# A change to a kernel

A Trainium2 kernel in raw Bass. Each change is traced through the code before it is run; then its result is given, and at the end why.

## The inputs

From the reference program:

~~~python
D_MODEL = 1024
BATCH = 1
SEQ = 256
DEPTH = 2
D_FF = 2816
FFN_HALF = 0.5
DN_HEAD_DIM = 128
DN_HEADS = D_MODEL // 128
DN_WIDTH = DN_HEADS * DN_HEAD_DIM
DN_CONV = 4
DN_CHUNK = 64
SB_HEAD_DIM = 128
SB_HEADS = D_MODEL // 128
SB_WIDTH = SB_HEADS * SB_HEAD_DIM
SB_BLOCK = 128
IN_SIZES = (3 * DN_WIDTH, DN_WIDTH, DN_HEADS, DN_HEADS, SB_WIDTH, SB_WIDTH, SB_WIDTH, D_MODEL, D_MODEL)
N_IN = 4 * DN_WIDTH + 2 * DN_HEADS + 3 * SB_WIDTH + 2 * D_MODEL
RMS_EPS = 1e-6
L2_EPS = 1e-6
CHUNK = 64
Q_BLOCK = 128
HEAD_DIM = 64
NORM_EPS = 1e-6
A_HEADS = 4
A_W = A_HEADS * HEAD_DIM
A_LEFT_CHUNKS = 8
A_MAX_REL = 128
B_HEADS = 4
B_Q_LORA = 256
B_KV_LORA = 128
B_NOPE = 64
B_ROPE = 32
B_V = 64
ROPE_THETA = 10000.0
C_HEADS = 4
C_W = C_HEADS * HEAD_DIM
FORGET_BIAS_MEAN = 3.0
CONV_CH = 256
CONV_K = 31
N_BRANCH = 4
BRANCH_W = 256
D_FF_2 = 4 * D_MODEL
IN_COLS = sum(IN_SPLITS)
_drawn_inputs = setup_inputs
def setup_inputs(seed=0):
    out = dict(first_inputs(seed))
    for name, value in second_inputs(seed + 1).items():
        if name != "x":
            out[name + "_2"] = value
    return out
def setup_inputs(seed=0):
    import zlib
    import numpy as np
    out = dict(_drawn_inputs(seed))
    spreads = {}
    factors = {'b_gate_2': 8.0,
     'rel_bias_2': 3.882,
     'g_q_lat_2': 8.0,
     'g_kv_lat_2': 7.959,
     'b_dw_2': 3.899,
     'g_conv_ln_2': 2.877,
     'b_conv_ln_2': 8.0}
    for name, (base, spread) in spreads.items():
        noise = np.random.default_rng([zlib.crc32(name.encode()), seed]).standard_normal(out[name].shape)
        drawn = base * np.exp(spread * noise) if base else spread * noise
        out[name] = __import__('jax').numpy.asarray(drawn.astype(out[name].dtype))
    for name, factor in factors.items():
        out[name] = (out[name] * factor).astype(out[name].dtype)
    return out
~~~

## The kernel

This version passes the check below. Parts that the changes do not touch are left out, as marked.

~~~python
import math
from contextlib import ExitStack
import concourse.bass as bass
from concourse import mybir
F32 = mybir.dt.float32
F32R = mybir.dt.float32r
I32 = mybir.dt.int32
ALU = mybir.AluOpType
ACT = mybir.ActivationFunctionType
AX = mybir.AxisListType
P = 128
D = 1024
T = 256
TT = T // P
KC = D // P
DEPTH = 2
EPS = 1e-6
UNIT = 2048
# ... lines 19 to 33 left out
GROUPS = HEADS // 2
# ... lines 35 to 41 left out
class Event:
    def __init__(self, sem, per, start=0):
        self.sem, self.per, self.start = sem, per, start
    def __call__(self, layer, step=0):
        return self.sem, layer * self.per + (self.start + step + 1)
    def reused(self, per):
        return Event(self.sem, per, DEPTH * self.per + self.start)
def constants():
# ... lines 50 to 60 left out
    parts["eye"] = np.broadcast_to(np.eye(BLK).reshape(1, -1), (P, BLK * BLK))
# ... lines 62 to 88 left out
def hybrid_stack_kernel(nc, d, out):
    ctx = ExitStack()
    with ctx:
        def sb(name, shape, dt=F32):
            return ctx.enter_context(nc.sbuf_tensor(name, shape, dt))
        def sem(name):
            return ctx.enter_context(nc.semaphore(name))
        bank = [ctx.enter_context(nc.psum_tensor(f"bank{i}", [P, 512], F32)) for i in range(8)]
        room = [KC * WIDE_2, UNIT, UNIT]
        raw1 = sb("raw1", [P, room[1]])
        raw2 = sb("raw2", [P, room[2]])
        pre = [sb(f"pre{i}", [P, 2, T + 3]) for i in range(2)]
        const_cols = sb("const_cols", [P, 4])
        sumsq = sb("sumsq", [P, 4])
        dt_bias = sb("dt_bias", [P, DEPTH * HEADS])
        a_log = sb("a_log", [P, DEPTH * HEADS])
        b_forget = sb("b_forget", [P, DEPTH * 4])
        xhi = sb("xhi", [P, KC, T], F32R)
        xlo = sb("xlo", [P, KC, T], F32R)
        yhi = sb("yhi", [P, KC, T], F32R)
        ylo = sb("ylo", [P, KC, T], F32R)
        x = sb("x", [P, TT, D])
        gate_bias = sb("gate_bias", [P, DEPTH * 32])
        lnv = sb("lnv", [P, TT])
# ... lines 113 to 124 stand in the diff
        def const(name):
            a, b = CONST_AT[name]
            return table[:, a:b]
        ident, ones, le, ge = const("ident"), const("ones"), const("le"), const("ge")
        eps, one, ln_scale, half_pi = [const_cols[:, i:i + 1] for i in range(4)]
        NV = 104
        cols = sb("cols", [P, NV])
        arena = sb("arena", [P, ARENA])
        dw = sb("dw", [P, DEPTH * 62])
        rotary = sb("rotary", [96, 2 * T])
        rows = arena[:, 4096:4224]
        gate_rows = arena[0:DEPTH * 32, 4608:4736]
        dw_rows = arena[0:DEPTH * 62, 4736:4864]
        ext = arena[0:DEPTH * 4, 4864:5248]
        positions = arena[64:96, 5248:5504].bitcast(I32)
        angle, turns, angle_tmp = [arena[64:96, 5504 + i * 256:5760 + i * 256] for i in range(3)]
        bias_rows = nc.dram_tensor("bias_rows", [DEPTH * 4, 384], F32, kind="Internal")
        def bias_by_row(l):
            return bass.AP(tensor=bias_rows, offset=l * 4 * 384 + 1, ap=[[1, P], [384, 4], [1, T]])
        conv_rows = arena[0:96, 4352:4608].rearrange("p (l n) -> p l n", l=DEPTH)
        small = sb("small", [P, 240])
# ... lines 146 to 204 left out
        for name, per in (("ffn1_norm", 8), ("mix_norm", 8), ("ffn2_norm", 8), ("g_mix_2", 8), ("g_ffn_2", 8),
# ... lines 206 to 208 left out
            at += DEPTH * per
# ... lines 210 to 227 left out
        def unit(r0, u, i=0):
# ... lines 229 to 235 left out
        def split_hi(e, n, size=UNIT):
# ... lines 237 to 239 left out
            e.activation(whi[s][:, 0:size], raw[s][:, 0:size], ACT.Copy).then_inc(hi_done[s], 1)
# ... lines 241 to 382 left out
        def late_lo_dve(e, j, chunks):
            for c in chunks:
                e.wait_ge(xhi_done, j * KC + (c + 1))
                e.scalar_tensor_tensor(xlo[:, c, :], tq[c], late_gain(j, c), xhi[:, c, :].bitcast(F32),
                                       ALU.mult, ALU.subtract).then_inc(xlo_done, 1)
        def late_hi_act(e, j, chunks):
            for c in chunks:
                e.wait_ge(xt_done, j * KC + (c + 1))
                e.activation(xhi[:, c, :], tq[c], ACT.Copy, scale=late_gain(j, c)).then_inc(xhi_done, 1)
# ... lines 392 to 397 left out
        def late_scale_act(e, j):
# ... lines 399 to 402 left out
            e.activation(rstd[:], lnv[:], ACT.Exp, scale=-0.5).then_inc(late_norm, 1)
            e.wait_ge(late_norm, d * 5 + SCALE_READY)
            e.activation(diag[:, 0:P], ident, ACT.Copy, scale=rstd[:, 0:1])
            e.activation(diag[:, P:T], ident, ACT.Copy, scale=rstd[:, 1:2]).then_inc(late_norm, 1)
# ... lines 407 to 410 left out
        def spread_act(e, j):
            e.wait_ge(spread_product, late(j) + 1)
            e.activation(spread, bank[1][:, 0:T], ACT.Copy).then_inc(spread_done, 1)
# ... lines 414 to 445 left out
        def rstd_act(e, j, between=None):
# ... lines 447 to 452 left out
            e.activation(rstd[:, 0:1], lnv[:, 0:1], ACT.Exp, scale=-0.5).then_inc(rstd_done, 1)
# ... lines 454 to 464 left out
            e.activation(rstd[:, 1:2], lnv[:, 1:2], ACT.Exp, scale=-0.5).then_inc(rstd_done, 1)
# ... lines 466 to 469 left out
        def xhi_act(e, j, gain):
            for c in range(KC):
                e.wait_ge(xt_done, j * KC + (c + 1))
                e.activation(xhi[:, c, :], tp[c], ACT.Copy, scale=gain(c)).then_inc(xhi_done, 1)
# ... lines 474 to 481 left out
        def xlo_dve(e, j, gain):
            for c in range(KC):
                e.wait_ge(xhi_done, j * KC + (c + 1))
                e.scalar_tensor_tensor(xlo[:, c, :], tp[c], gain(c), xhi[:, c, :].bitcast(F32),
                                       ALU.mult, ALU.subtract).then_inc(xlo_done, 1)
# ... lines 487 to 520 left out
        def gain_load(e, name, signal):
            a, per = COL[name]
            e.dma_start(rows[a:a + DEPTH * per, :], d[name].rearrange("l (c p) -> (l c) p", p=P)).then_inc(signal, 16)
# ... lines 524 to 593 left out
        def ffn1_act(e, l, r0, u0, j, f):
# ... lines 595 to 607 left out
            def exp_of_gate(i):
# ... lines 609 to 613 left out
                e.activation(eg, eg, ACT.Exp, scale=-1.0).then_inc(gate_act, 1)
                e.wait_ge(gate_act, n * 4 + EXP)
                e.activation(eg, eg, ACT.Ln, bias=one).then_inc(gate_act, 1)
            def sigmoid_of_gate(i):
                n = f * FF1_BLOCKS + i
                e.wait_ge(gate_dve, n * 3 + LOG_SIGMOID)
                e.activation(eg, eg, ACT.Exp).then_inc(gate_act, 1)
            def split_h(i):
# ... lines 622 to 625 left out
                e.activation(hhi[i % 2].rearrange("p c t -> p (c t)"), hbuf, ACT.Copy).then_inc(hhi_done, 1)
# ... lines 627 to 639 left out
        def setup_dve(e):
# ... lines 641 to 656 left out
            e.tensor_copy(ext[:, 257:384], ext[:, 256:257].to_broadcast([DEPTH * 4, 127])).then_inc(angle_step, 1)
# ... lines 658 to 664 left out
        def ffn1_dve(e, l, r0, u0, j, f):
# ... lines 666 to 686 left out
            def log_sigmoid_of_gate(i):
                n = f * FF1_BLOCKS + i
                e.wait_ge(gate_act, n * 4 + LN)
                e.scalar_tensor_tensor(eg, gbuf, 0.0, eg, ALU.min, ALU.subtract).then_inc(gate_dve, 1)
# ... lines 691 to 700 left out
            def split_h(i):
                e.wait_ge(hhi_done, f * FF1_BLOCKS + i + 1)
                e.tensor_tensor(hlo[i % 2].rearrange("p c t -> p (c t)"), hbuf,
                                hhi[i % 2].rearrange("p c t -> p (c t)").bitcast(F32), ALU.subtract).then_inc(hlo_done, 1)
# ... lines 705 to 719 left out
            if l == DEPTH - 1 and u0:
# ... lines 721 to 732 left out
        N1 = len(IN1)
# ... lines 734 to 753 left out
        Ab, Mb, Lb, Ub, Tb = [[dbuf(g, j) for g in range(GROUPS)] for j in range(5)]
        egb = [arena[:, 18464 + g * 256:18464 + (g + 1) * 256].rearrange("p (i n) -> p i n", i=2) for g in range(GROUPS)]
        T_blocks = arena[:, 16384:18432].rearrange("p (b c) -> p b c", c=BLK)
        M_columns = arena[:, 16384:18432].rearrange("p (c b) -> p c b", c=BLK)
        small_l, small_t, small_o = [arena[:, a:a + n] for a, n in ((10240, 256), (10496, 256), (10752, 64))]
        quarter = [p[:, :, 3:3 + T] for p in pre]
        merged = arena[:, 8192:10240].rearrange("p (c t) -> p c t", t=T)
        sgms = [arena[:, a:a + 512].rearrange("p (h t) -> p h t", h=2) for a in (10240, 11264)]
# ... lines 762 to 768 stand in the diff
        V = {n: ev(n, p) for n, p in dict(
            exp_b=1, one_b=1, beta_done=1, a_shift=1, abs_a=1,
            exp_a=1, ln_a=1, softplus_a=1, exp_alog=1, g_done=1, cum_product=1, cum_kept=1, exp_cum=1, ebg_done=1,
            pre_copied=12, tap=48, kept=16, s_abs=16, s_exp=16, s_ln=16, s_min=16, s_sigmoid=16, silu=16,
# ... lines 773 to 779 stand in the diff
            ws_product=4, v_new=4, q_decayed=4, od_product=4, od_squared=4, od_sum=4, od_ln=4, od_r=4, od_norm=4,
            od_gated=4, oa_hi=4, oa_lo=4,
            p_abs=8, p_exp=8, p_ln=8, p_min=8, p_sigmoid=8, p_scaled=8, p_merged=8, m_hi=4, m_lo=4).items()}
        def mix1_unit(r0, u0, n):
            return unit(r0, u0 + n)
        def mix1_sync(e, l, r0, u0):
            w = d["w_in"]
# ... lines 787 to 805 left out
        def b4(i):
            return bank[i][:].rearrange("p (i n) -> p i n", i=4)
# ... lines 808 to 882 left out
        def pair_gate_pe(e, l, r0, u0, n):
            if n == 1:
                e.wait_ge(*V["l_done"](l, place(2)))
# ... lines 886 to 890 left out
        def pair_branch_pe(e, l, r0, u0, n, between=None):
            if n < 2:
                e.wait_ge(*V["l_done"](l, place(2 * n + 1)))
# ... lines 894 to 918 left out
        def silu_log_act(e, l, n):
            m = SILU.index(n)
            if n in CONV:
                e.wait_ge(*V["tap"](l, CONV.index(n) * 4 + 3))
# ... lines 923 to 928 left out
            e.activation(sg[m % 2], sg[m % 2], ACT.Exp, scale=-1.0).then_inc(V["s_exp"].sem, 1)
            e.wait_ge(*V["s_exp"](l, m))
            e.activation(sg[m % 2], sg[m % 2], ACT.Ln, bias=one).then_inc(V["s_ln"].sem, 1)
        def silu_exp_act(e, l, n):
            m = SILU.index(n)
            e.wait_ge(*V["s_min"](l, m))
            e.activation(sg[m % 2], sg[m % 2], ACT.Exp).then_inc(V["s_sigmoid"].sem, 1)
        def silu_min_dve(e, l, n):
            m = SILU.index(n)
            e.wait_ge(*V["s_ln"](l, m))
            e.scalar_tensor_tensor(sg[m % 2], home(n), 0.0, sg[m % 2], ALU.min, ALU.subtract).then_inc(V["s_min"].sem, 1)
# ... lines 940 to 943 left out
        def keep_unit_act(e, l, r0, u0, n):
            kind, g = IN1[n]
            wait_unit(e, r0, u0, n)
            if n in CONV:
                i = CONV.index(n)
                if i >= 2:
                    e.wait_ge(*V["tap"](l, (i - 2) * 4 + 3))
                e.activation(pre[i % 2][:, :, 3:3 + T], b2(n % 2), ACT.Copy).then_inc(V["pre_copied"].sem, 1)
# ... lines 952 to 956 left out
            elif kind == "sv":
                e.activation(sv[:, :, g * 256:(g + 1) * 256], b2(n % 2), ACT.Copy).then_inc(V["kept"].sem, 1)
            else:
                e.activation(home(n), mix1_bank(n)[:], ACT.Copy).then_inc(V["kept"].sem, 1)
        def mix1_act(e, l, r0, u0, j):
            split_hi(e, unit(r0, u0))
            norm_act(e, j, lambda c: col("mix_norm", l, c), unit(r0, u0 + 1))
            for n in range(N1 + TAIL):
# ... lines 965 to 993 left out
                if n - 4 in NORM:
# ... lines 995 to 1003 left out
                    e.activation(rr[m % 2], rr[m % 2], ACT.Exp, scale=-0.5, bias=bias).then_inc(V["rnorm"].sem, 1)
# ... lines 1005 to 1024 left out
        def merged_hi_act(e, l, r0, u0, g):
            e.wait_ge(*V["p_merged"](l, 4 + g))
            wait_unit(e, r0, u0, 42)
            e.activation(xhi[:, 2 * g:2 * g + 2, :], merged[:, 2 * g:2 * g + 2, :], ACT.Copy).then_inc(V["m_hi"].sem, 1)
        def merged_lo_dve(e, l, g):
            e.wait_ge(*V["m_hi"](l, g))
            e.tensor_tensor(xlo[:, 2 * g:2 * g + 2, :], merged[:, 2 * g:2 * g + 2, :],
                            xhi[:, 2 * g:2 * g + 2, :].bitcast(F32), ALU.subtract).then_inc(V["m_lo"].sem, 1)
# ... lines 1033 to 1036 left out
        def pair_gate_act(e, l, r0, u0, n):
            sgm = gate_home(n)
            wait_unit(e, r0, u0, N1 + 2 * n)
            if n < 2:
                e.wait_ge(*V["tap"](l, (len(CONV) - 1) * 4 + 3))
# ... lines 1042 to 1045 left out
            e.activation(sgm, sgm, ACT.Exp, scale=-1.0).then_inc(V["p_exp"].sem, 1)
            e.wait_ge(*V["p_exp"](l, n))
            e.activation(sgm, sgm, ACT.Ln, bias=one).then_inc(V["p_ln"].sem, 1)
        def pair_sigmoid_act(e, l, n):
            e.wait_ge(*V["p_min"](l, n))
            e.activation(gate_home(n), gate_home(n), ACT.Exp).then_inc(V["p_sigmoid"].sem, 1)
        def oa_act(e, l, r0, u0):
            wait_unit(e, r0, u0, N1 + 7)
            for g in range(GROUPS):
                e.wait_ge(*V["od_gated"](l, g))
                e.activation(yhi[:, 2 * g:2 * g + 2, :], qT[:, 2 * g:2 * g + 2, :], ACT.Copy).then_inc(V["oa_hi"].sem, 1)
        def mix1_dve(e, l, r0, u0, j):
            xlo_dve(e, j, lambda c: col("mix_norm", l, c))
            split_lo(e, unit(r0, u0 + 1))
            for n in range(N1 + TAIL):
# ... lines 1061 to 1087 left out
                if n in CONV:
# ... lines 1089 to 1094 left out
                    for tap in (3, 2, 1, 0):
                        if tap == 0 and head_at(n, 0) is not None:
                            stick_softplus_dve(e, l, head_at(n, 0))
                        for b in range(2):
                            o = HOME[k][:, 2 * g + b, :]
                            w = conv_w[:, bass.ds(l * 96 + (tap * 24 + k * 8 + 2 * g + b), 1)]
                            src = pre[i % 2][:, b, tap:tap + T]
                            if tap == 3:
                                ins = e.tensor_scalar(o, src, w, None, ALU.mult)
                            else:
                                if b == 0:
# ... lines 1106 to 1113 stand in the diff
            for n in range(2, PAIRS):
                for i in (0, 1):
                    m = N1 + 2 * n + i + 2
                    last = n == PAIRS - 1 and i == 1
                    if last:
                        merged_lo_dve(e, l, 0)
                    if N1 + 7 <= m < U_MIX1 and not last:
                        split_lo(e, unit(r0, u0 + m))
                    if i == 0:
                        pair_min_dve(e, l, n)
                    else:
                        pair_scaled_dve(e, l, r0, u0, n)
                if n == 3:
                    for g in range(GROUPS):
                        e.wait_ge(*V["oa_hi"](l, g))
                        e.tensor_tensor(ylo[:, 2 * g:2 * g + 2, :], qT[:, 2 * g:2 * g + 2, :],
                                        yhi[:, 2 * g:2 * g + 2, :].bitcast(F32), ALU.subtract).then_inc(V["oa_lo"].sem, 1)
# ... lines 1131 to 1138 left out
        def pair_min_dve(e, l, n):
            e.wait_ge(*V["p_ln"](l, n))
            e.scalar_tensor_tensor(gate_home(n), halves_of(gate_bank(n)), 0.0, gate_home(n), ALU.min, ALU.subtract)\
             .then_inc(V["p_min"].sem, 1)
        def pair_scaled_dve(e, l, r0, u0, n):
            g = n % 4
            e.wait_ge(*V["p_sigmoid"](l, n))
            wait_unit(e, r0, u0, N1 + 2 * n + 1)
            mg = merged[:, 2 * g:2 * g + 2, :]
            if n < 4:
                e.tensor_tensor(quarter[n] if n < 2 else mg, gate_home(n), halves_of(branch_out_bank(n)), ALU.mult)\
                 .then_inc(V["p_scaled"].sem, 1)
                e.wait_ge(*V["p_scaled"](l, n))
                e.sem_inc(V["p_merged"].sem)
            else:
                e.wait_ge(*V["p_merged"](l, n - 1))
                e.tensor_tensor(ytmp, gate_home(n), halves_of(branch_out_bank(n)), ALU.mult).then_inc(V["p_scaled"].sem, 1)
                e.wait_ge(*V["p_scaled"](l, n))
                e.tensor_tensor(mg, quarter[g] if g < 2 else mg, ytmp, ALU.add).then_inc(V["p_merged"].sem, 1)
# ... lines 1158 to 1163 left out
        def small_act_1(e, l):
            e.wait_ge(*V["kept"](l, PLAIN.index(BA_AT)))
            e.activation(th(bt), b_of(ba), ACT.Exp, scale=-1.0).then_inc(V["exp_b"].sem, 1)
# ... lines 1167 to 1169 left out
            e.activation(bt[:, 16:32], bt[:, 16:32], ACT.Exp, scale=-1.0).then_inc(V["exp_a"].sem, 1)
            e.wait_ge(*V["exp_a"](l))
            e.activation(bt[:, 16:32], bt[:, 16:32], ACT.Ln, bias=one).then_inc(V["ln_a"].sem, 1)
            e.activation(gg[:, 16:24], a_log[:, bass.ds(l * HEADS, HEADS)], ACT.Exp).then_inc(V["exp_alog"].sem, 1)
# ... lines 1174 to 1191 left out
        def small_act_2(e, l):
            e.wait_ge(*V["cum_product"](l))
            e.activation(cum[:, 0:16], bank[7][:, 0:16], ACT.Copy).then_inc(V["cum_kept"].sem, 1)
            e.wait_ge(*V["cum_kept"](l))
            e.activation(cum[:, 16:32], cum[:, 0:16], ACT.Exp).then_inc(V["exp_cum"].sem, 1)
        def small_dve_2(e, l):
            e.wait_ge(*V["exp_cum"](l))
            e.tensor_tensor(ebg[:, 0:16], cum[:, 16:32], beta[:, 0:16], ALU.mult).then_inc(V["ebg_done"].sem, 1)
# ... lines 1200 to 1236 left out
        def stick_softplus_act(e, l, h):
# ... lines 1238 to 1243 left out
            e.activation(sp, sp, ACT.Exp, scale=-1.0).then_inc(V["z_exp"].sem, 1)
            e.wait_ge(*V["z_exp"](l, h))
            e.activation(sp, sp, ACT.Ln, bias=one).then_inc(V["z_ln"].sem, 1)
        def stick_weights_act(e, l, g):
# ... lines 1248 to 1251 left out
            e.activation(w, z, ACT.Exp).then_inc(V["w_exp"].sem, 1)
        def stick_keep_act(e, l, g):
            e.wait_ge(*V["o_product"](l, g))
            e.activation(yhi[:, g, :], bank[6 + g % 2][:, 0:256], ACT.Copy).then_inc(V["o_hi"].sem, 1)
# ... lines 1256 to 1259 left out
        def stick_minus_dve(e, l, g):
            z, sp, w = att[g % 2]
            e.wait_ge(*V["r_product"](l, g))
            e.tensor_tensor(z, z, bank[4 + g % 2][:, 0:384], ALU.subtract).then_inc(V["z_minus"].sem, 1)
        def stick_keep_dve(e, l, g):
            e.wait_ge(*V["o_hi"](l, g))
            e.tensor_tensor(ylo[:, g, :], bank[6 + g % 2][:, 0:256], yhi[:, g, :].bitcast(F32), ALU.subtract)\
# ... lines 1267 to 1269 left out
        def tile_col(a, g, i):
            c = (i % 2) * 8 + 2 * g + i // 2
            return a[:, c:c + 1]
# ... lines 1273 to 1275 left out
        def kk_pe(e, g):
            for i in range(4):
                h, t = 2 * g + i // 2, i % 2 * P
                mm = e.matmul(b4(4 + g)[:, i, :], kT[:, h, t:t + P], kT[:, h, t:t + P], start=True, stop=True)
            mm.then_inc(V["kk"].sem, 1)
# ... lines 1281 to 1283 left out
        def mix1_delta_pe(e, l, r0, u0):
            e.wait_ge(*V["o_lo"](l, HEADS - 1))
            e.wait_ge(*V["cum_kept"](l))
            for g in range(GROUPS):
                if g < 2:
                    e.wait_ge(*V["pre_copied"](l, len(CONV) - 2 + g))
                for i in range(4):
                    mm = e.transpose(b4(g)[:, i, :], tile_col(cum, g, i).to_broadcast([P, P]), ident)
                mm.then_inc(V["g_rows"].sem, 1)
            pair_gate_pe(e, l, r0, u0, 0)
            e.wait_ge(*V["normed"](l, len(NORM) - 1))
            for g in KK_ORDER[:3]:
                kk_pe(e, g)
            for g in range(GROUPS):
                if g == GROUPS - 1:
                    def last_keys():
                        e.wait_ge(*V["p_min"](l, 0))
# ... lines 1301 to 1307 stand in the diff
                mm.then_inc(V["qk"].sem, 1)
            e.wait_ge(*V["m_ready"](l, GROUPS - 1))
            e.wait_ge(*V["attn_done"](l, 0))
            for c in range(BLK):
                mm = e.matmul(bank[0][:, c * BLK:(c + 1) * BLK], M_columns[:, c, :], const("row_of"), start=True, stop=True)
            mm.then_inc(V["gathered"].sem, 1)
            pair_gate_pe(e, l, r0, u0, 1)
            pair_branch_pe(e, l, r0, u0, 1)
            for b in range(4):
# ... lines 1317 to 1319 left out
                else:
                    e.wait_ge(*V["l_compact"](l))
                for i in range(4):
                    mm = e.transpose(b4(b)[:, i, :], Ub[b][:, i, :], ident)
# ... lines 1324 to 1326 left out
            for g in range(GROUPS):
                for i in range(4):
                    mm = e.transpose(b4(g)[:, i, :], Tb[g][:, i, :], ident)
                mm.then_inc(V["tu_product"].sem, 1)
            for s in range(LOW, LEVELS):
                last = s == LEVELS - 1
                for g in range(GROUPS):
                    e.wait_ge(*V["tu_done"](l, (s - LOW) * 4 + g))
                    for i in range(4):
                        if last:
                            mm = e.matmul(b4(g)[0:64, i, 64:P], Lb[g][:, i, 0:64], Ub[g][:, i, 64:P], start=True, stop=True)
                        else:
                            mm = e.matmul(b4(g)[:, i, :], Lb[g][:, i, :], Ub[g][:, i, :], start=True, stop=True)
                    mm.then_inc(V["m_product"].sem, 1)
                for g in range(GROUPS):
# ... lines 1342 to 1344 left out
                    for i in range(4):
                        if last:
                            mm = e.matmul(b4(g)[0:64, i, 0:64], Tb[g][:, i, 0:64], Mb[g][:, i, 64:P], start=True, stop=True)
                        else:
                            mm = e.matmul(halves(b4(g)[:, i, 0:64], s, False), Tb[g][:, i, :],
                                          halves(Mb[g][:, i, :], s, True)[:, :, 1, :], start=True, stop=True)
                    mm.then_inc(V["tu_product"].sem, 1)
                if not last:
                    for g in range(GROUPS):
# ... lines 1354 to 1356 left out
                        for i in range(4):
                            mm = e.transpose(b4(4 + g)[:, i, :], Ub[g][:, i, :], ident)
                        mm.then_inc(V["t_turned"].sem, 1)
            for g in range(GROUPS):
# ... lines 1361 to 1363 left out
                for i in range(4):
                    h, t = 2 * g + i // 2, i % 2 * P
                    e.transpose(b4(g)[:, i, :], kT[:, h, t:t + P], ident)
                    mm = e.transpose(b4(4 + g)[:, i, :], vT[:, h, t:t + P], ident)
                mm.then_inc(V["kv_turned"].sem, 1)
            for g in range(GROUPS):
                e.wait_ge(*V["k_scaled"](l, g))
                e.wait_ge(*V["v_scaled"](l, g))
                for i in range(4):
                    mm = e.matmul(b4(g)[:, i, :], Ub[g][:, i, :], Tb[g][:, i, :], start=True, stop=True)
                for hh in range(2):
                    mm = e.matmul(b4(4 + g)[:, hh, :], Mb[g][:, 2 * hh + 1, :], Ub[g][:, 2 * hh + 1, :], start=True, stop=True)
                mm.then_inc(V["uw_product"].sem, 1)
            for g in range(GROUPS):
                e.wait_ge(*V["u_kept"](l, g))
                e.wait_ge(*V["w_copied"](l, g))
                for hh in range(2):
                    mm = e.matmul(b4(4 + g)[:, 2 + hh, :], vT[:, 2 * g, hh * P:(hh + 1) * P], Lb[g][:, 2 * hh, :],
                                  start=True, stop=True)
                mm.then_inc(V["s_product"].sem, 1)
            for g in range(GROUPS):
                e.wait_ge(*V["s_kept"](l, g))
                for hh in range(2):
                    mm = e.matmul(b4(4 + g)[:, hh, :], kT[:, 2 * g, hh * P:(hh + 1) * P],
                                  kT[:, 2 * g + 1, hh * P:(hh + 1) * P], start=True, stop=True)
                mm.then_inc(V["ws_product"].sem, 1)
            for g in range(GROUPS):
                e.wait_ge(*V["v_new"](l, g))
                e.wait_ge(*V["q_decayed"](l, g))
                for hh in range(2):
                    o = b2(g)[:, hh, :]
                    e.matmul(o[:, 0:P], Lb[g][:, 2 * hh, :], Ab[g][:, 2 * hh, :], start=True, stop=True)
                    e.matmul(o[:, P:T], kT[:, 2 * g + 1, hh * P:(hh + 1) * P], qT[:, 2 * g + hh, P:T], start=True,
                             stop=False)
                    mm = e.matmul(o[:, P:T], vT[:, 2 * g + 1, hh * P:(hh + 1) * P], Ab[g][:, 2 * hh + 1, :],
                                  start=False, stop=True)
                mm.then_inc(V["od_product"].sem, 1)
            for g in range(GROUPS):
                e.wait_ge(*V["od_squared"](l, g))
                e.matmul(bank[4 + g][:], ones, Mb[g].rearrange("p i n -> p (i n)"), start=True, stop=True)\
# ... lines 1404 to 1410 left out
        def mix1_delta_act(e, l, r0, u0):
            for g in range(GROUPS):
                if g == GROUPS - 1:
                    pair_gate_act(e, l, r0, u0, 0)
                e.wait_ge(*V["g_rows"](l, g))
                for hh in range(2):
                    up = e.activation(egb[g][:, hh, :], b4(g)[:, 2 * hh + 1, :], ACT.Exp)
                up.then_inc(V["egb_done"].sem, 1)
                for i in range(4):
                    up = e.activation(Ab[g][:, i, :], b4(g)[:, i, :], ACT.Abs, scale=-1.0, bias=tile_col(cum, g, i))
                up.then_inc(V["x_abs"].sem, 1)
# ... lines 1422 to 1429 stand in the diff
            split_hi(e, unit(r0, u0 + N1 + 3))
            silu_exp_act(e, l, N1 - 1)
            e.wait_ge(*V["gathered"](l))
            e.activation(small_l, bank[0][:, 0:256], ACT.Copy).then_inc(V["l_compact"].sem, 1)
            split_hi(e, unit(r0, u0 + N1 + 4))
            pair_gate_act(e, l, r0, u0, 1)
            for b in (1, 3):
                e.wait_ge(*V["scattered"](l, b))
                e.activation(T_blocks[:, :, 4 * b:4 * b + 4], b4(b).rearrange("p c k -> p k c"), ACT.Copy)\
                 .then_inc(V["t_kept_s"].sem, 1)
            pair_sigmoid_act(e, l, 1)
            split_hi(e, unit(r0, u0 + N1 + 5))
            split_hi(e, unit(r0, u0 + N1 + 6))
            for k in range(2 * GROUPS):
                e.wait_ge(*V["t_turned"](l, k))
                e.activation(flat(Tb[k % GROUPS]), bank[4 + k % GROUPS][:], ACT.Copy).then_inc(V["t_level"].sem, 1)
            for g in range(GROUPS):
                e.wait_ge(*V["kv_turned"](l, g))
                e.wait_ge(*V["ebg_done"](l))
                for i in range(4):
                    e.activation(Mb[g][:, i, :], b4(g)[:, i, :], ACT.Copy, scale=tile_col(ebg, g, i))
                e.wait_ge(*V["ekd_done"](l, g))
                for hh in range(2):
                    up = e.activation(vT[:, 2 * g, hh * P:(hh + 1) * P], b4(g)[:, 2 * hh, :], ACT.Copy,
                                      scale=ekd[:, 2 * g + hh:2 * g + hh + 1])
                up.then_inc(V["k_scaled"].sem, 1)
            for g in range(GROUPS):
                e.wait_ge(*V["uw_product"](l, g))
                e.activation(kT[:, 2 * g, :], bank[4 + g][:, 0:256], ACT.Copy).then_inc(V["w_copied"].sem, 1)
            for g in range(GROUPS):
                e.wait_ge(*V["s_product"](l, g))
                e.activation(kT[:, 2 * g + 1, :], bank[4 + g][:, 256:512], ACT.Copy).then_inc(V["s_kept"].sem, 1)
            for g in range(GROUPS):
                e.wait_ge(*V["od_product"](l, g))
                e.activation(flat(Mb[g]), bank[g][:], ACT.Square).then_inc(V["od_squared"].sem, 1)
            for g in range(GROUPS):
                e.wait_ge(*V["od_sum"](l, g))
                e.activation(flat(Tb[g]), bank[4 + g][:], ACT.Ln, bias=eps, scale=1.0 / P).then_inc(V["od_ln"].sem, 1)
                e.wait_ge(*V["od_ln"](l, g))
                e.activation(flat(Tb[g]), flat(Tb[g]), ACT.Exp, scale=-0.5).then_inc(V["od_r"].sem, 1)
        def attn_dve(e, l, which):
            for g in which:
                e.wait_ge(*V["a_mask"](l, g))
                e.wait_ge(*V["qk"](l, g))
# ... lines 1474 to 1481 stand in the diff
                o = small_o[:, 0:j * (BLK - 1 - j)].rearrange("p (c r) -> p c r", c=j)
                if j > 1:
                    e.wait_ge(*V["t_step"](l, j - 2))
                e.tensor_tensor(o, L[:, j:j + 1, j + 1:BLK].to_broadcast(shape), Tc[:, 0:j, j:j + 1].to_broadcast(shape),
                                ALU.mult).then_inc(V["t_outer"].sem, 1)
                e.wait_ge(*V["t_outer"](l, j - 1))
                e.tensor_tensor(Tc[:, 0:j, j + 1:BLK], Tc[:, 0:j, j + 1:BLK], o, ALU.subtract).then_inc(V["t_step"].sem, 1)
            e.wait_ge(*V["t_step"](l, BLK - 3))
            e.wait_ge(*V["silu"](l, len(SILU) - 1))
            shape = [P, 4, P // BLK, BLK]
            for b in range(4):
                e.tensor_tensor(flat(Ub[b]).rearrange("p (c k r) -> p c k r", c=4, k=P // BLK),
# ... lines 1494 to 1510 stand in the diff
                for i in range(4):
                    up = e.scalar_tensor_tensor(Lb[g][:, i, :], b4(4 + g)[:, i, :], tile_col(beta, g, i), Mb[g][:, i, :],
                                                ALU.mult, ALU.mult)
                up.then_inc(V["l_done"].sem, 1)
                if g == 2:
                    pair_min_dve(e, l, 0)
            attn_dve(e, l, range(3))
            split_lo(e, unit(r0, u0 + N1 + 2))
            silu_min_dve(e, l, N1 - 1)
# ... lines 1520 to 1531 stand in the diff
            for s in range(LOW, LEVELS):
                last = s == LEVELS - 1
                mask = const(f"level{s}").unsqueeze(1).to_broadcast([P, 4, 64 if last else P])
                for g in range(GROUPS):
                    e.wait_ge(*V["m_product"](l, (s - LOW) * 4 + g))
                    if last:
                        e.tensor_tensor(Mb[g][:, :, 64:P], b4(g)[:, :, 64:P], mask, ALU.mult)\
                         .then_inc(V["w_kept"].sem, 1)
                    else:
                        e.tensor_tensor(Mb[g], b4(g), mask, ALU.mult).then_inc(V["w_kept"].sem, 1)
                if s == LOW:
                    pair_scaled_dve(e, l, r0, u0, 1)
                for g in range(GROUPS):
                    e.wait_ge(*V["tu_product"](l, (s - LOW) * 4 + 4 + g))
                    if last:
                        u, o = Ub[g][0:64, :, 64:P], b4(g)[0:64, :, 0:64]
                    else:
                        u, o = pairs(Ub[g], s)[:, :, :, 1, :], packed(b4(g), s)
                    e.tensor_tensor(u, u, o, ALU.subtract).then_inc(V["tu_done"].sem, 1)
                if s < LEVELS - 1:
                    split_lo(e, unit(r0, u0 + N1 + s))
            for g in range(GROUPS):
                e.wait_ge(*V["kv_turned"](l, g))
                for i in range(4):
                    up = e.tensor_scalar(Tb[g][:, i, :], b4(4 + g)[:, i, :], tile_col(beta, g, i), None, ALU.mult)
# ... lines 1557 to 1560 left out
            for g in range(GROUPS):
                e.wait_ge(*V["ws_product"](l, g))
                e.wait_ge(*V["u_kept"](l, g))
                e.tensor_tensor(vT[:, 2 * g + 1, :].rearrange("p (h n) -> p h n", h=2), Lb[g][:, 1:4:2, :],
                                b4(4 + g)[:, 0:2, :], ALU.subtract).then_inc(V["v_new"].sem, 1)
# ... lines 1566 to 1571 left out
        def mix1_pool(e, l):
            def mask_decay(g):
                e.wait_ge(*V["decay"](l, g))
                e.tensor_tensor(Ab[g], Mb[g], le.unsqueeze(1).to_broadcast([P, 4, P]), ALU.mult)\
                 .then_inc(V["a_mask"].sem, 1)
# ... lines 1577 to 1581 left out
            for g in KK_ORDER:
                if g == 3:
                    mask_decay(g)
                e.wait_ge(*V["l_done"](l, place(g)))
                e.wait_ge(*V["a_mask"](l, g))
                finish_waits(e)
                shape = [P, 4, P // BLK, BLK]
                e.tensor_tensor(M_columns[:, :, g * 32:(g + 1) * 32].rearrange("p c (i k) -> p i k c", i=4),
                                Lb[g].rearrange("p i (k c) -> p i k c", c=BLK),
                                const("below").rearrange("p (k c) -> p k c", c=BLK).unsqueeze(1).to_broadcast(shape), ALU.mult)\
                 .then_inc(V["m_ready"].sem, 1)
            silu_pool(e, l, N1 - 1)
            for g in range(GROUPS):
                e.wait_ge(*V["egb_done"](l, g))
                e.wait_ge(*V["qk"](l, g))
# ... lines 1597 to 1653 left out
        W = {n: next(spare).reused(p) for n, p in dict(
# ... lines 1655 to 1659 left out
            tap=31, mean=1, centred=1, c_sq=1, c_var=1, c_ln=1, c_r=1, c_norm=1, c_bias=1, c_abs=1, c_exp=1, c_l=1,
# ... lines 1661 to 1747 left out
        def mix2_pe(e, l, r0, u0, j):
            norm_pe(e, j)
            for n in range(B2):
# ... lines 1751 to 1796 left out
                if n == MEAN_AT:
                    e.wait_ge(*W["tap"](l, CONV_K - 1))
# ... lines 1799 to 1904 left out
        def mix2_act(e, l, r0, u0, j):
# ... lines 1906 to 1908 left out
            for n in range(O2 + 2):
# ... lines 1910 to 1920 left out
                if n == 3:
                    e.wait_ge(*W["k_turned"](l))
                    e.activation(bkv[0:96, 1, :], bank[3][0:96, 0:T], ACT.Copy).then_inc(W["k_kept"].sem, 1)
# ... lines 1924 to 1926 left out
                if n == 4:
# ... lines 1928 to 1932 left out
                    e.activation(lat_r, lat_r, ACT.Exp, scale=-0.5).then_inc(W["lat_r"].sem, 1)
# ... lines 1934 to 1936 left out
                if i is not None:
# ... lines 1938 to 1940 left out
                    e.activation(PTb[i % 2], bank[2][:, 0:384], ACT.Copy).then_inc(W["pt_kept"].sem, 1)
# ... lines 1942 to 1959 left out
                if k is not None:
                    e.wait_ge(*W["g_min"](l, k))
                    e.activation(gates[:, k, :], gates[:, k, :], ACT.Exp).then_inc(W["g_sig"].sem, 1)
                if n == 4:
# ... lines 1964 to 1966 left out
                    e.activation(cfe, cfe, ACT.Exp, scale=-1.0).then_inc(W["cf_exp"].sem, 1)
# ... lines 1968 to 1972 left out
                    e.activation(rtmp2, rtmp2, ACT.Exp, scale=-1.0).then_inc(W["d_exp"].sem, 1)
                    e.wait_ge(*W["d_exp"](l))
                    e.activation(rtmp2, rtmp2, ACT.Ln, bias=one).then_inc(W["d_ln"].sem, 1)
                if n == 5:
                    e.wait_ge(*W["d_min"](l))
                    e.activation(rtmp2, rtmp2, ACT.Exp).then_inc(W["d_sig"].sem, 1)
# ... lines 1979 to 1981 left out
                if n == MEAN_AT + 3:
# ... lines 1983 to 1985 left out
                    e.activation(cr, cr, ACT.Exp, scale=-0.5).then_inc(W["c_r"].sem, 1)
                if n == MEAN_AT + 4:
# ... lines 1988 to 1990 left out
                    e.activation(csq, csq, ACT.Exp, scale=-1.0).then_inc(W["c_exp"].sem, 1)
                    e.wait_ge(*W["c_exp"](l))
                    e.activation(csq, csq, ACT.Ln, bias=one).then_inc(W["c_l"].sem, 1)
                if n == MEAN_AT + 5:
                    e.wait_ge(*W["c_min"](l))
                    e.activation(csq, csq, ACT.Exp).then_inc(W["c_sig"].sem, 1)
                if n == MEAN_AT + 6:
                    e.wait_ge(*W["c_out"](l))
                    e.activation(yhi[:, 6:8, :].rearrange("p c t -> p (c t)"), cy, ACT.Copy).then_inc(W["c_hi"].sem, 1)
# ... lines 2000 to 2002 left out
                if k is not None:
                    e.wait_ge(*W["g_abs"](l, k))
                    e.activation(gtmp[k % 2], gtmp[k % 2], ACT.Exp, scale=-1.0).then_inc(W["g_exp"].sem, 1)
                    e.wait_ge(*W["g_exp"](l, k))
                    e.activation(gtmp[k % 2], gtmp[k % 2], ACT.Ln, bias=one).then_inc(W["g_ln"].sem, 1)
        def keep_unit2_act(e, l, r0, u0, n):
# ... lines 2009 to 2024 left out
            elif IN2[n] == "dval":
                e.wait_ge(*W["pads"](l))
                e.activation(dpad[:, :, CONV_K - 1:], b2(n % 2), ACT.Copy).then_inc(W["kept"].sem, 1)
            elif IN2[n] == "bkv":
                e.activation(bkv[:, 0, :], src[:, 0:T], ACT.Copy).then_inc(W["kept"].sem, 1)
            elif IN2[n] == "dgate":
                e.activation(dgate, src, ACT.Copy).then_inc(W["kept"].sem, 1)
# ... lines 2032 to 2042 left out
            else:
                dst = KEEP2[IN2[n]].rearrange("p c t -> p (c t)")
                e.activation(dst, src, ACT.Copy, scale=0.125 if IN2[n] == "aq" else 1.0).then_inc(W["kept"].sem, 1)
        def keep_up_act(e, l):
# ... lines 2047 to 2058 left out
            e.activation(bv.rearrange("p t n -> p (t n)"), bank[7][:], ACT.Copy).then_inc(W["v_kept"].sem, 1)
# ... lines 2060 to 2082 left out
        def mix2_dve(e, l, r0, u0, j):
            xlo_dve(e, j, lambda c: col("g_mix_2", l, c))
            split_lo(e, unit(r0, u0 + 1))
            tap = 0
            for n in range(O2 + 2):
# ... lines 2088 to 2127 left out
                if g >= 0:
                    e.wait_ge(*W["m_hi"](l, g))
                    e.tensor_tensor(xlo[:, 2 * g:2 * g + 2, :], merged2[:, 2 * g:2 * g + 2, :],
                                    xhi[:, 2 * g:2 * g + 2, :].bitcast(F32), ALU.subtract).then_inc(W["m_lo"].sem, 1)
# ... lines 2132 to 2139 left out
                if n == 4:
# ... lines 2141 to 2147 left out
                    e.scalar_tensor_tensor(rtmp2, dgate, 0.0, rtmp2, ALU.min, ALU.subtract).then_inc(W["d_min"].sem, 1)
                if n == 5:
                    e.wait_ge(*W["cf_ln"](l))
                    e.scalar_tensor_tensor(lf, cfy, 0.0, cfe, ALU.min, ALU.subtract).then_inc(W["lf"].sem, 1)
# ... lines 2152 to 2174 left out
                if n == MEAN_AT + 5:
                    e.wait_ge(*W["c_l"](l))
                    e.scalar_tensor_tensor(csq, cy, 0.0, csq, ALU.min, ALU.subtract).then_inc(W["c_min"].sem, 1)
# ... lines 2178 to 2182 left out
                for _ in range(TAPS_AT.get(n, 0)):
                    if tap == 0:
                        e.wait_ge(*W["u_done"](l))
                    else:
                        e.wait_ge(*W["tap"](l, tap - 1))
# ... lines 2188 to 2194 left out
                    up.then_inc(W["tap"].sem, 1)
# ... lines 2196 to 2289 left out
        def ffn2_act(e, l, r0, u0, j):
# ... lines 2291 to 2297 left out
            def split_h(i):
# ... lines 2299 to 2302 left out
                e.activation(hhi[i % 2].rearrange("p c t -> p (c t)"), hbuf, ACT.Copy).then_inc(W["h_hi"].sem, 1)
# ... lines 2304 to 2456 left out
~~~

## The check

Each version is built for the chip and then run in the instruction-level simulator with its race detector on. The run must end, and the outputs must be finite and agree with the reference within bounds. A version can fail by a data race, a semaphore race, a deadlock, NaN or inf, wrong values, a read of memory that it has not written, or a refusal by the build. The simulator fills memory that was never written with NaN and refuses most reads of bytes that still belong to an earlier tile. The race detector takes semaphore waits and drains, with what follows from them, as order. Queue order serves between TensorE's matmuls and transposes, except in the row-tile case below; on another engine it does not order a compute instruction's write after an earlier compute instruction's read, whatever the distance. It also counts as data races, when nothing orders them, two engines on one PSUM bank and 32-partition quadrant, reads included; two matmuls from different row tiles of one tiling mode into one bank and quadrant; and two Pool instructions in which different Q7 cores both read or both write the same 16 partitions, the cores being counted from each operand's start partition. A wait on an engine's compute instruction covers its earlier compute instructions. Most reads of SBUF or PSUM bytes last written under another tensor's name are refused, padding included.

## Change 1, to the kernel above

~~~diff
--- before.py
+++ after.py
@@ -113,12 +113,12 @@
         rstd = sb("rstd", [P, TT])
         whi1 = sb("whi1", [P, room[1]], F32R)
         whi2 = sb("whi2", [P, room[2]], F32R)
-        whi0 = sb("whi0", [P, room[0]], F32R)
         wlo1 = sb("wlo1", [P, room[1]], F32R)
         wlo2 = sb("wlo2", [P, room[2]], F32R)
+        whi0 = sb("whi0", [P, room[0]], F32R)
+        conv_w = sb("conv_w", [P, DEPTH * 96])
+        raw0 = sb("raw0", [P, room[0]])
         wlo0 = sb("wlo0", [P, room[0]], F32R)
-        raw0 = sb("raw0", [P, room[0]])
-        conv_w = sb("conv_w", [P, DEPTH * 96])
         later_keys = sb("later_keys", [P, 384])
         raw, whi, wlo = [raw0, raw1, raw2], [whi0, whi1, whi2], [wlo0, wlo1, wlo2]
         table = sb("table", [P, CONSTANTS.shape[1]])
@@ -762,7 +762,6 @@
         ytmp = arena[:, 10752:11264].rearrange("p (h t) -> p h t", h=2)
         ba, bt, bu, beta, gg, cum, ebg = [small[:, i * 32:(i + 1) * 32] for i in range(7)]
         ekd = small[:, 224:232]
-        glast = small[:, 232:240]
         def ev(name, per):
             return Event(sem(name), per)
         ba_in = ev("ba_in", 1)
@@ -773,7 +772,7 @@
             squared=16, square_sum=16, ln_sum=16, rnorm=16, normed=16,
             z_product=8, z_kept=8, z_abs=8, z_exp=8, z_ln=8, softplus=8, r_product=8, z_minus=8,
             w_exp=8, o_product=8, o_hi=8, o_lo=8,
-            g_rows=4, x_abs=4, glast_kept=4, ekd_done=4, egb_done=4, kk=4, qk=4, decay=4, a_mask=4, l_done=4,
+            g_rows=4, x_abs=4, ekd_done=4, egb_done=4, kk=4, qk=4, decay=4, a_mask=4, l_done=4,
             attn_done=4, m_ready=4, gathered=1, l_compact=1, t_first=1, t_outer=14, t_step=14, spread=4, scattered=4, t_kept_v=2,
             t_kept_s=2, m_product=12, w_kept=12, tu_product=16, tu_done=16, t_turned=8, t_level=8,
             kv_turned=4, k_scaled=4, v_scaled=4, uw_product=4, u_kept=4, w_copied=4, s_product=4, s_kept=4,
@@ -1106,8 +1105,6 @@
                                     e.wait_ge(*V["tap"](l, i * 4 + 2 - tap))
                                 ins = e.scalar_tensor_tensor(o, src, w, o, ALU.mult, ALU.add)
                         ins.then_inc(V["tap"].sem, 1)
-                        if n == N1 - 1 and tap < 3:
-                            keep_last_dve(e, l, 2 - tap)
                 if n == BA_AT:
                     small_dve_1(e, l)
             mix1_delta_dve(e, l, r0, u0)
@@ -1301,7 +1298,6 @@
                         kk_pe(e, 0)
                     pair_branch_pe(e, l, r0, u0, 0, last_keys)
                 e.wait_ge(*V["x_abs"](l, g))
-                e.wait_ge(*V["glast_kept"](l, g))
                 for i in range(4):
                     h, t = 2 * g + i // 2, i % 2 * P
                     mm = e.matmul(b4(g)[:, i, :], kT[:, h, t:t + P], qT[:, h, t:t + P], start=True, stop=True)
@@ -1422,8 +1418,8 @@
                 e.wait_ge(*V["x_abs"](l, g))
                 e.activation(flat(Mb[g]), flat(Ab[g]), ACT.Exp, scale=-1.0).then_inc(V["decay"].sem, 1)
             for g in range(GROUPS):
-                e.wait_ge(*V["glast_kept"](l, g))
-                e.activation(ekd[:, 2 * g:2 * g + 2], glast[:, 2 * g:2 * g + 2], ACT.Exp).then_inc(V["ekd_done"].sem, 1)
+                e.wait_ge(*V["decay"](l, g))
+                e.activation(ekd[:, 2 * g:2 * g + 2], Mb[g][:, 0:4:2, P - 1], ACT.Copy).then_inc(V["ekd_done"].sem, 1)
             split_hi(e, unit(r0, u0 + N1 + 2))
             pair_sigmoid_act(e, l, 0)
             silu_log_act(e, l, N1 - 1)
@@ -1474,8 +1470,9 @@
                 e.tensor_tensor(flat(Ab[g]), bank[g][:], flat(Ab[g]), ALU.mult).then_inc(V["attn_done"].sem, 1)
         def blocks_dve(e, l):
             L, Tc = [a.rearrange("p (c r) -> p c r", c=BLK) for a in (small_l, small_t)]
+            e.wait_ge(*V["gathered"](l))
+            e.tensor_tensor(small_t, const("eye"), bank[0][:, 0:256], ALU.subtract).then_inc(V["t_first"].sem, 1)
             e.wait_ge(*V["l_compact"](l))
-            e.tensor_tensor(small_t, const("eye"), small_l, ALU.subtract).then_inc(V["t_first"].sem, 1)
             e.wait_ge(*V["t_first"](l))
             for j in range(1, BLK - 1):
                 shape = [P, j, BLK - 1 - j]
@@ -1494,17 +1491,8 @@
                                 Tc[:, 4 * b:4 * b + 4, :].unsqueeze(2).to_broadcast(shape),
                                 const("block_of").unsqueeze(1).unsqueeze(3).to_broadcast(shape), ALU.mult)\
                  .then_inc(V["spread"].sem, 1)
-        def keep_last_dve(e, l, g):
-            e.wait_ge(*V["g_rows"](l, g))
-            e.wait_ge(*V["x_abs"](l, g))
-            for hh in range(2):
-                up = e.tensor_tensor(glast[:, 2 * g + hh:2 * g + hh + 1], b4(g)[:, 2 * hh, P - 1:P],
-                                     tile_col(cum, g, 2 * hh), ALU.subtract)
-            up.then_inc(V["glast_kept"].sem, 1)
         def mix1_delta_dve(e, l, r0, u0):
             for g in KK_ORDER:
-                if g == GROUPS - 1:
-                    keep_last_dve(e, l, g)
                 e.wait_ge(*V["kk"](l, place(g)))
                 e.wait_ge(*V["decay"](l, g))
                 e.wait_ge(*V["beta_done"](l))
@@ -1520,12 +1508,12 @@
             attn_dve(e, l, range(3, 4))
             split_lo(e, unit(r0, u0 + N1 + 3))
             blocks_dve(e, l)
-            pair_scaled_dve(e, l, r0, u0, 0)
-            pair_min_dve(e, l, 1)
             for b in (0, 2):
                 e.wait_ge(*V["scattered"](l, b))
                 e.tensor_copy(T_blocks[:, :, 4 * b:4 * b + 4], b4(b).rearrange("p c k -> p k c"))\
                  .then_inc(V["t_kept_v"].sem, 1)
+            pair_scaled_dve(e, l, r0, u0, 0)
+            pair_min_dve(e, l, 1)
             for g in range(GROUPS):
                 e.wait_ge(*V["tu_product"](l, g))
                 e.tensor_copy(flat(Ub[g]), bank[g][:]).then_inc(V["tu_done"].sem, 1)
~~~

### Trace

1. The hunks, in order.
- H1: the SBUF allocation order of `whi0`, `conv_w`, `raw0`, `wlo0` changes; names and sizes stay.
- H2: the view `glast = small[:, 232:240]` goes.
- H3: the semaphore `glast_kept` (4 per layer) goes from `V`.
- H4: the calls of `keep_last_dve` for g = 0, 1, 2 in the VectorE tap loop go.
- H5: TensorE no longer waits on `glast_kept` before the `qk` matmuls into `b4(g)`.
- H6: ScalarE fills `ekd[:, 2g:2g+2]` by a Copy of `Mb[g][:, 0:4:2, P - 1]` after `decay`, in place of Exp of `glast`.
- H7: VectorE forms `small_t` from `bank[0][:, 0:256]` after `gathered`; the wait on `l_compact` moves below it.
- H8: `keep_last_dve` and its call for g = 3 go.
- H9: `pair_scaled_dve(e, l, r0, u0, 0)` and `pair_min_dve(e, l, 1)` move below the `T_blocks` copies for b = 0, 2.

2. H1. The same four tensors are allocated, so the total is unchanged. `conv_w` is 192 × 4 = 768 bytes, and every tensor has 4-byte elements, so each start remains element-aligned. No tensor changes name or writer. This hunk has no effect on the check.

3. H2, H3. The printed uses of `glast` and `glast_kept` are in H5, H6 and H8, and all are removed. `W` takes semaphores through `next(spare)`. The definition of `spare` is left out, so the effect of one semaphore fewer in `V` cannot be traced.

4. H7, who touches bank 0 after `gathered`. The producer is TensorE:
`mm = e.matmul(bank[0][:, c * BLK:(c + 1) * BLK], M_columns[:, c, :], const("row_of"), ...)` for c in `range(BLK)`, then `mm.then_inc(V["gathered"].sem, 1)`.
`T_blocks` covers 2048 columns, `small_l` holds 256 = BLK × BLK, and `t_step=14` equals BLK − 2, so BLK = 16. The matmuls fill columns 0..255. With per = 1, `V["gathered"](l)` is value 1 for layer 0 and value 2 for layer 1.
ScalarE, unchanged:
`e.wait_ge(*V["gathered"](l))`
`e.activation(small_l, bank[0][:, 0:256], ACT.Copy).then_inc(V["l_compact"].sem, 1)`.
VectorE, new:
`e.wait_ge(*V["gathered"](l))`
`e.tensor_tensor(small_t, const("eye"), bank[0][:, 0:256], ALU.subtract).then_inc(V["t_first"].sem, 1)`
`e.wait_ge(*V["l_compact"](l))`.
Both instructions read bank 0, partitions 0..127, all four quadrants, and both are released by the same increment.

5. Does anything order the VectorE read after the ScalarE read? Earlier VectorE waits on ScalarE events are `decay` (in the `KK_ORDER` loop) and `s_ln` (in `silu_min_dve(e, l, N1 - 1)`). `s_ln` comes from `silu_log_act(e, l, N1 - 1)`, which stands above the `small_l` copy. `split_lo(e, unit(r0, u0 + N1 + 3))` has its body left out. Its partner `split_hi(e, unit(r0, u0 + N1 + 3))` also stands above the copy, and the first `split_hi` below the copy is N1 + 4. `a_mask` and `qk` in `attn_dve` are produced before `gathered`. The one event that covers the copy is `l_compact`, and that wait now follows the read. No order exists in this direction.

6. Does anything order the ScalarE read after the VectorE read? The last ScalarE waits before the copy are `s_min` in `silu_exp_act(e, l, N1 - 1)` and `gathered`. `s_min` comes from `silu_min_dve`, above `blocks_dve`. `gathered` follows `m_ready` and `attn_done(l, 0)`, which both precede the new read. No printed ScalarE line waits on `t_first`. `split_hi(.., N1 + 3)` is partly left out, but VectorE's `split_lo(.., N1 + 3)` stands above `blocks_dve`, so that pair lies before the read. The Trainium skill, page "PSUM — Partial Sum Buffer", states that two different engines on one bank and 32-partition quadrant at once raise a collision error, a ScalarE read against a VectorE read included. The check counts this pairing as a data race. It arises in layer 0 at `gathered` = 1, whichever engine goes first.

7. H7, legality and values. One tensor input is in SBUF (`const("eye")`, 256 columns) and one in PSUM, which VectorE allows; the output is fp32 in SBUF. The values equal those of `small_l`. The later reads of `L` still follow `l_compact`. The next TensorE write to bank 0 is the transpose for b = 0, and its waits are partly left out. `spread` follows the `t_step` chain, which follows `t_first`.

8. H6, values and shape. `Ab[g][:, i, :]` is |cum[p] − row[n]| through `ACT.Abs, scale=-1.0, bias=tile_col(cum, g, i)`, and `Mb[g]` is exp(−that). For g = 0, i = 0 and 2 give `tile_col` columns 0 and 1; for g = 3 they give columns 6 and 7. The old value was exp(row[127] − cum[p]) for i = 2·hh. The new one is exp(−|row[127] − cum[p]|), equal when the cumulative log decay never rises. The lines producing `gg` are mostly left out. The shapes are [128, 2] on both sides, with a step of 256 elements inside the partition. `decay(l, g)` = 4l + g + 1 covers the write on the same engine, and `ekd_done` still counts 4 per layer.

9. H6, later writers of `Mb[g]`. VectorE writes `Mb[g]` at level LOW after `m_product`. That follows `tu_done`, `tu_product` and the transposes of `Tb`, and VectorE has waited on `l_compact` in `blocks_dve`. `l_compact` is a later ScalarE instruction than the `ekd` copies, so it covers them. The ScalarE write of `Mb[g]` after `kv_turned` follows through the same chain. Pool only reads `Mb` before then. Against these two writes the new read is closed by `l_compact`.

10. H4, H5, H8, waits that go: `g_rows`, `x_abs` on VectorE and `glast_kept` on TensorE and ScalarE. The readers of `b4(g)` after the `g_rows` transposes are now only the `egb` and `Ab` activations, both covered by `e.wait_ge(*V["x_abs"](l, g))`, which stays before the `qk` matmuls. VectorE still waits on `decay(l, g)` before `Lb[g]`, and `decay` follows `x_abs` and `g_rows`. One side order is lost: `glast_kept` for g = 0..2 also told TensorE and ScalarE how far the taps had gone. TensorE keeps `normed` and ScalarE keeps its `tap` waits, with the remaining uses left out.

11. H9, is there a cycle? VectorE now waits on `scattered(l, 0)` and `(l, 2)` before `pair_scaled_dve(0)` and `pair_min_dve(1)`. TensorE runs `pair_gate_pe(1)` and `pair_branch_pe(1)` before the transposes that raise `scattered`. Their printed waits are `l_done` at `place(2)` and `place(3)`, raised above `blocks_dve`. Their other waits are left out. A wait there on `p_scaled(l, 0)` or `p_min(l, 1)` would deadlock, but no printed line holds one. ScalarE's `pair_sigmoid_act(e, l, 1)` waits on `p_min(l, 1)` after its own `scattered` waits for b = 1, 3, which agrees with the new order. `p_scaled` and `p_min` keep their increment order.

12. Weighing. The pair of reads on bank 0 in steps 4 to 6 is unordered on every schedule, and rests on printed lines. It is met at `gathered` = 1 in layer 0, before VectorE reaches the reordered block of step 11, so it outranks that possible deadlock. A build refusal through `spare` is possible only on lines left out. The forecast is a data race, a PSUM bank conflict between ScalarE and VectorE on `bank[0]`.

Verdict before the run: it fails with a data race (chance of passing: 4 in 100).

### Result

The version failed with a data race.

~~~text
PsumBankConflict: PSUM bank conflict (core 0): Activation READ(bank0) and the earlier DVE READ(bank0) both use PSUM bank 0, partitions 0-31, and nothing orders them: the earlier instruction is DVE instruction #360 and engine Activation is only synchronized with DVE instructions through #357.
Prior Instruction I-6194 : DVE TensorTensor wait:S[gathered]>=1 out=[dt.float32@arena_set+10496:[[19712, 128], [1, 256]]] in=[dt.float32@table_set+921:[[1177, 128], [1, 256]], dt.float32@bank0_set:[[512, 128], [1, 256]]] op=AluOpType.subtract  update:S[t_first]++1
Current Instruction I-2154 : ACT Activation wait:S[gathered]>=1 out=[dt.float32@arena_set+10240:[[19712, 128], [1, 256]]] in=[dt.float32@bank0_set:[[512, 128], [1, 256]], 0, 1, 0] func=ActivationFunctionType.Copy  update:S[l_compact]++1
~~~

## Trying a fix

Steps 4 to 6 found this fault. The message's DVE #360 is the new `small_t` subtract, updating `t_first`; the Activation is the `small_l` copy, updating `l_compact`. Both wait only for `gathered` >= 1. H7's lowered `l_compact` wait set it off; raising that wait alone orders the bank 0 reads.

~~~diff
--- before.py
+++ after.py
@@ -1472,6 +1472,6 @@
             L, Tc = [a.rearrange("p (c r) -> p c r", c=BLK) for a in (small_l, small_t)]
             e.wait_ge(*V["gathered"](l))
+            e.wait_ge(*V["l_compact"](l))
             e.tensor_tensor(small_t, const("eye"), bank[0][:, 0:256], ALU.subtract).then_inc(V["t_first"].sem, 1)
-            e.wait_ge(*V["l_compact"](l))
             e.wait_ge(*V["t_first"](l))
             for j in range(1, BLK - 1):
~~~

The VectorE read now starts only after the `small_l` copy has completed, so the two readers of bank 0 are ordered in both layers. `l_compact` depends on nothing in `blocks_dve`, so no cycle arises, and no semaphore count changes. The TensorE rewrite of bank 0 likely follows `spread`, which follows `t_first`. The remaining risk is a hidden fault in H9's order or in the values of H6, both resting partly on left-out lines. Chance of passing: 84 in 100.

The patched version passed the check.

The run confirms that, with the wait raised, the whole version passes in the simulator; the patched version was not run on a chip. The patch cures the fault. It gives up part of H7: the subtract again starts after `l_compact`, so the two reads cannot overlap. Having ScalarE wait on `t_first` before its copy is another place. The forecast's link from `spread` to the bank 0 rewrite rests on left-out waits. No run tested H6 or H9 alone.

## Why change 1 failed

The rule is the check's, and the Trainium skill, page "PSUM — Partial Sum Buffer", agrees: two different engines on one bank and 32-partition quadrant at once collide, reads included. Before the change VectorE waited on `l_compact` and then read `small_l` in SBUF, so ScalarE was the one reader of the gathered columns.

A chip is exposed too: by that page overlapping reads raise error 1004 and mostly return wrong data; whether these two overlap in time on a chip is not run.

The trace in hindsight. The forecast was right, and steps 4 to 6 decided it. Step 5's list of earlier VectorE waits on ScalarE events is incomplete: `pair_min_dve(e, l, 0)` also waits on `p_ln(l, 0)`, which `pair_gate_act(e, l, r0, u0, 0)` raises above the copy, so the step's conclusion stands. Steps 3, 5 to 8, 10 and 11 rested partly on left-out lines; the message confirms step 6. The patched version also leaves `glast_kept` out and keeps the `ekd` copy and the moved `pair_scaled_dve` and `pair_min_dve`, so the doubts on `spare`, the sign of the decay, the lost tap order and the deadlock are settled for the simulator, on the whole version and not hunk by hunk.

To carry over. When a read moves from an SBUF copy to the PSUM bank it was copied from, list every other engine that touches that bank in the same 32-partition quadrants after the same producer's increment, readers included, and check that a wait orders the two or that one engine does both reads.
